# A change to a kernel

A Trainium2 kernel in raw Bass. Each change is traced through the code before it is run; then its result is given, and at the end why.

## The inputs

From the reference program:

~~~python
D_MODEL = 1024
BATCH = 1
SEQ = 512
DEPTH = 2
GRID_W = 64
CTX_LEN = 256
MIX_WIDTH = D_MODEL
NA_HEADS = 6
NA_HEAD_DIM = 64
NA_WIDTH = NA_HEADS * NA_HEAD_DIM
NA_WIN_H = 8
NA_WIN_W = 16
NA_QBLOCK = 16
NA_STRIP = NA_QBLOCK + NA_WIN_W
DIFF_HEADS = 4
DIFF_QK_DIM = 48
DIFF_V_DIM = 2 * DIFF_QK_DIM
DIFF_WIDTH = DIFF_HEADS * DIFF_V_DIM
DIFF_QBLOCK = 128
ROPE_BASE = 10000.0
CONV_WIDTH = MIX_WIDTH - NA_WIDTH - DIFF_WIDTH
CONV_TAPS = 31
COL_SPLITS = (NA_WIDTH, NA_WIDTH, DIFF_WIDTH, DIFF_WIDTH,
              NA_WIDTH, NA_WIDTH, DIFF_WIDTH, DIFF_WIDTH,
              CONV_WIDTH, CONV_WIDTH, CONV_WIDTH)
IN_COLS = 4 * NA_WIDTH + 4 * DIFF_WIDTH + 3 * CONV_WIDTH
EPS = 1e-6
NEG_INF = -1e30
CHUNK = 64
NORM_EPS = 1e-6
FFN_HALF = 0.5
D_FF = 2816
A_HEAD_DIM = 64
A_WIDTH = D_MODEL // 2
A_HEADS = A_WIDTH // A_HEAD_DIM
W_LORA = 64
A_LORA = 64
G_LORA = 128
GN_EPS = 64e-5
A_PROJ = 3 * A_WIDTH + W_LORA + A_LORA + G_LORA
B_WIDTH = D_MODEL // 2
B_BLOCKS = 8
def setup_inputs(seed=0):
    out = dict(first_inputs(seed))
    for name, value in second_inputs(seed + 1).items():
        if name != "x":
            out[name + "_2"] = value
    return out
def setup_inputs(seed=0):
    import zlib
    import numpy as np
    out = dict(_drawn_inputs(seed))
    spreads = {}
    factors = {'na_rpb': 8.0,
     'diff_lq1': 3.847,
     'diff_lk1': 3.18,
     'conv_b': 3.907,
     'conv_ln_b': 6.978,
     'l0_k_k_2': 34.151,
     'l0_k_a_2': 4.872,
     'l0_lnx_b_2': 5.23,
     'l0_gate_a_b_2': 8.0,
     'l0_gate_x_b_2': 8.0,
     'l0_ffn2_post_g_2': 3.397,
     'l1_ffn1_post_g_2': 3.596,
     'l1_ffn2_pre_g_2': 3.256,
     'l1_ffn2_post_g_2': 4.622,
     'l1_mix_post_g_2': 3.031}
    for name, (base, spread) in spreads.items():
        noise = np.random.default_rng([zlib.crc32(name.encode()), seed]).standard_normal(out[name].shape)
        drawn = base * np.exp(spread * noise) if base else spread * noise
        out[name] = __import__('jax').numpy.asarray(drawn.astype(out[name].dtype))
    for name, factor in factors.items():
        out[name] = (out[name] * factor).astype(out[name].dtype)
    return out
~~~

## The kernel

This version passes the check below. Parts that the changes do not touch are left out, as marked.

~~~python
import math
from contextlib import ExitStack
import numpy as np
import concourse.bass as bass
from concourse import mybir
P = 128
D = 1024
DT = D // P
T = 512
TC = 256
TA = T + TC
DEPTH = 2
# ... lines 13 to 20 left out
CONV_W, TAPS = 256, 31
PAD = TAPS // 2
CONV_TOK = PAD + T + PAD + TC + PAD
CONV_OUT = T + PAD + TC
# ... lines 25 to 30 left out
CH = 128
NCH = T // CH
# ... lines 33 to 54 left out
    at, out = 0, {}
# ... lines 56 to 60 left out
CONSTS, N_CONST = {}, 0
# ... lines 62 to 111 left out
    def sig(self, name, *event, by=1):
        if name not in self.sems:
            self.sems[name] = self.new("s_" + name)
        self.count[name] = self.count.get(name, 0) + by
        self.latest = (self.sems[name], self.count[name])
        if event:
            self.value[event] = self.latest
        return self.sems[name], by
    def also(self, *event):
        self.value[event] = self.latest
    def at(self, *event):
        return self.value[event] if self.final else (None, 0)
    def last(self):
        return self.latest
# ... lines 126 to 128 left out
    def wait_ge(self, sem, value):
        if self.final and self.reached.get(id(sem), 0) < value:
            self.reached[id(sem)] = value
            self.e.wait_ge(sem, value)
class Mute:
    def then_inc(self, sem, by):
        return self
# ... lines 136 to 139 left out
    preload_act_table_set = matmul
def build(nc, ins, out_dram):
# ... lines 142 to 145 left out
    ADD, SUB, MUL, MAX = ALU.add, ALU.subtract, ALU.mult, ALU.max
    ctx = ExitStack()
    with ctx:
# ... lines 149 to 151 left out
        sig, also, at, last = counts.sig, counts.also, counts.at, counts.last
# ... lines 153 to 164 left out
        pairs = [ctx.enter_context(nc.psum_tensor(f"banks{i}", [P, 1024], f32)) for i in range(4)]
        banks = [pairs[i // 2][:, 512 * (i % 2):512 * (i % 2) + 512] for i in range(8)]
# ... lines 167 to 169 left out
        def col(name, i=0, n=1, rows=P, base=0):
            a = COLUMNS[name][0] + i
            return par[base:base + rows, a:a + n]
        ident, ones, head_ones = C("ident"), C("ones"), C("head_ones")
# ... lines 174 to 178 left out
            def take(self, *shape, dtype=f32):
                Area.made += 1
                t = nc.alloc_sbuf_tensor_at(f"area{Area.made}", [P, *shape], dtype, offset=self.at)
                self.at += 4 * int(np.prod(shape))
                self.at += -self.at % 32
                assert self.at <= self.end, (self.at - self.end) / 4
                return t[tuple(slice(None) for _ in range(len(shape) + 1))]
# ... lines 186 to 262 left out
        def mm(e, out, lhsT, rhs, first, stop):
            return e.matmul(out, lhsT, rhs, start=first, stop=stop, skip_group_check=True)
# ... lines 265 to 273 left out
        eps = const[:, CONSTS["eps"][0]:CONSTS["eps"][0] + 1]
        class Squares:
# ... lines 276 to 282 left out
            def square(self, q, e, s, j, src):
# ... lines 284 to 315 left out
            def root(self, q, e, s):
                c0, c1 = self.spans[s][1]
                rs = self.rs[:, c0:c1]
# ... lines 319 to 323 left out
        class Norm:
# ... lines 325 to 329 left out
            def each(self, s):
                c0, c1 = spans(self.total)[s]
                for j in range(DT):
                    yield s * DT + j, j, c0, c1
# ... lines 334 to 342 left out
            def act(self, q, e):
                for s in range(len(spans(self.total))):
                    for i, j, c0, c1 in self.each(s):
                        q.wait_ge(*at(self.tag, "full", i))
                        e.activation(h_hi[:, j, c0:c1], self.full[i % 3][:, 0:c1 - c0], ACT.Identity,
                                     bias=self.shift(j, s)).then_inc(*sig("h_hi", self.tag, "hi", i))
            def dve(self, q, e):
                for s in range(len(spans(self.total))):
                    q.wait_ge(*at(self.tag, "x", "rstd", s))
                    for i, j, c0, c1 in self.each(s):
                        if i >= 3:
                            q.wait_ge(*at(self.tag, "hi", i - 3))
                            q.wait_ge(*at(self.tag, "lo", i - 3))
                        e.scalar_tensor_tensor(self.full[i % 3][:, 0:c1 - c0], X(j, s), self.gain(j, s),
                                               self.squares.rs[:, c0:c1], MUL, MUL).then_inc(
                            *sig("norm_full", self.tag, "full", i))
                        if i:
                            self.lo(q, e, i - 1)
                self.lo(q, e, i)
# ... lines 362 to 382 left out
        class Unscaled:
# ... lines 384 to 393 left out
            def dve(self, q, e, j):
                q.wait_ge(*at(self.tag, "hi", j))
                e.scalar_tensor_tensor(g_lo[:, j, :], X(j, 0), self.gain(j), g_hi[:, j, :].bitcast(f32), MUL,
                                       SUB).then_inc(*sig("h_lo", self.tag, "lo", j))
# ... lines 398 to 400 left out
            def scaled(self, q):
# ... lines 402 to 419 left out
            def dve(self, q, e, s, j):
                c0, c1 = spans(self.total)[s]
                x, y = X(j, s), self.y[:, j, c0:c1]
                q.wait_ge(*at(self.tag, "y", "rstd", s))
                e.scalar_tensor_tensor(y, y, self.gain(j, s), self.squares.rs[:, c0:c1], MUL, MUL).then_inc(
                    *sig("post_step", self.tag, "step", s, j))
                q.wait_ge(*last())
                e.tensor_tensor(x, x, y, ADD).then_inc(*sig("x_new", self.tag, "x", s, j))
# ... lines 428 to 442 left out
            def dve(self, q, e):
                for i, (s, j) in enumerate(self.tiles):
                    self.add.dve(q, e, s, j)
                    if self.unscaled and j:
                        self.norm.dve(q, e, j - 1)
                if self.unscaled:
                    self.norm.dve(q, e, DT - 1)
                else:
                    self.norm.dve(q, e)
# ... lines 452 to 454 left out
        class Project:
# ... lines 456 to 460 left out
            def group(self, m, s):
# ... lines 462 to 465 left out
            def each(self):
                for m in range(len(self.pieces)):
                    for s, (c0, c1) in enumerate(spans(self.total)):
                        yield m, s, c0, c1, self.group(m, s), self.bank(m, s)
# ... lines 470 to 508 left out
        class ToTokens:
# ... lines 510 to 512 left out
            def turn(self, m, s):
                return self.first + self.p.group(m, s) - self.p.first
            def turn_back(self, q, e, m, s):
# ... lines 516 to 518 left out
                q.wait_ge(*at("evicted", self.p.group(m, s)))
                if t >= 2:
                    q.wait_ge(*at("turn evicted", t - 2))
# ... lines 522 to 532 left out
            def act(self, q, e):
                for m, s, c0, c1, u, bank in self.p.each():
# ... lines 535 to 539 left out
                    e.activation(self.ring[t % 2][0:self.p.width, 0:c1 - c0], bank, ACT.Copy).then_inc(
                        *sig("evicted_act", "evicted", u))
            def dve_scaled(self, q, e):
                groups = list(self.p.each())
                for m, s, c0, c1, u, bank in groups:
                    t = self.turn(m, s)
# ... lines 546 to 548 left out
                    e.tensor_tensor(self.ring[t % 2][0:self.p.width, 0:c1 - c0], bank, self.p.norm.rs, MUL).then_inc(
# ... lines 550 to 553 left out
            def copy(self, q, e, m, s, c0, c1, u, bank):
                w = self.p.width
                t, n = self.turn(m, s), (c1 - c0) // P
                q.wait_ge(*at("turned", t))
# ... lines 558 to 566 stand in the diff
        class ProjectOut:
            def __init__(self, tag, names_of, k_tiles, total, y, squares, ready, add=False, final=True):
                self.tag, self.k_tiles, self.total, self.y, self.squares = tag, k_tiles, total, y, squares
# ... lines 570 to 573 left out
            def group(self, m, s):
# ... lines 575 to 597 left out
            def dve(self, q, e):
                for m in range(DT):
                    for s, (c0, c1) in enumerate(spans(self.total)):
                        u = self.group(m, s)
                        yy, b = self.y[:, m, c0:c1], banks[u % 4][:, 0:c1 - c0]
                        q.wait_ge(*at("projected", u))
                        if self.add:
                            e.tensor_tensor(yy, yy, b, ADD).then_inc(*sig("evicted_dve", "evicted", u))
                        else:
                            e.tensor_copy(yy, b).then_inc(*sig("evicted_dve", "evicted", u))
            def act(self, q, e):
                for m in range(DT):
                    for n, _ in self.names[m]:
                        round_weights(q, e, n)
                    if self.final:
                        for s, (c0, c1) in enumerate(spans(self.total)):
                            q.wait_ge(*at("evicted", self.group(m, s)))
# ... lines 615 to 634 left out
            def dve(self, q, e):
                for i in range(1, len(self.tiles), 2):
                    self.lo(q, e, "z_lo_dve", i)
# ... lines 638 to 643 left out
        class Ffn:
# ... lines 645 to 670 left out
            def act(self, q, e):
                for half, (project, out) in enumerate(self.halves):
                    for m, s, c0, c1, u, bank in project.each():
                        round_weights(q, e, project.pieces[m])
                        if m % 2:
                            j = m // 2
                            sg, a = self.sg[j % 2], self.a[j % 2]
# ... lines 678 to 686 left out
            def dve(self, q, e):
                for half, (project, out) in enumerate(self.halves):
                    self.norm.scaled(q)
                    for m, s, c0, c1, u, bank in project.each():
                        j = m // 2
                        sg, a = self.sg[j % 2], self.a[j % 2]
                        q.wait_ge(*at("projected", u))
                        if m % 2 == 0:
                            if j >= 2:
                                q.wait_ge(*at(self.tag, "product", half, j - 2))
                            e.tensor_tensor(sg, bank, self.norm.rs, MUL).then_inc(*sig("evicted_dve", "evicted", u))
                            also(self.tag, "gate", half, j)
                            continue
                        if j >= 2:
                            q.wait_ge(*at(self.tag, "a", half, j - 2))
                        e.tensor_tensor(a, bank, self.norm.rs, MUL).then_inc(*sig("evicted_dve", "evicted", u))
                        q.wait_ge(*last())
                        q.wait_ge(*at(self.tag, "silu", half, j))
                        e.tensor_tensor(a, a, sg, MUL).then_inc(*sig("ffn_product", self.tag, "product", half, j))
                        q.wait_ge(*last())
                        q.wait_ge(*at(self.tag, "a hi", half, j))
                        e.tensor_tensor(self.a_lo[:, j, :], a, self.a_hi[:, j, :].bitcast(f32), SUB).then_inc(
                            *sig("a_split", self.tag, "a", half, j))
                    out.dve(q, e)
# ... lines 711 to 816 left out
        class NaStage:
# ... lines 818 to 847 left out
            def scores_pe(self, q, e, k):
                job, n, h_, tiles, local, k0, s, st, two = self.parts(k)
# ... lines 850 to 860 left out
                    mm(e, two[:, 0:T], C("turn"), flat[:, (6 - 2 * tiles[n]) * GRID_W:(14 - 2 * tiles[n]) * GRID_W],
                       True, False)
# ... lines 863 to 865 left out
            def turn_pe(self, q, e, k):
                job, n, h_, tiles, local, k0, s, st, two = self.parts(k)
# ... lines 868 to 877 left out
            def act(self, q, e):
# ... lines 879 to 889 left out
                for k in range(self.n + 2):
                    if k >= 2:
                        self.turns.copies(q, e, self.tag, k - 2, self.pt, True)
                    if k < self.n:
                        job, n, h_, tiles, local, k0, s, st, two = self.parts(k)
# ... lines 895 to 898 left out
                        e.activation(s, two[:, k0:TA], ACT.Exp, bias=st[:, 3:4], accum_out=st[:, 1:2]).then_inc(
                            *sig("na_exp", self.tag, "exp", k))
            def dve(self, q, e):
                self.v_of.dve(q, e)
                for m, s, c0, c1, u, bank in self.q_of.each():
                    q.wait_ge(*at("projected", u))
                    e.tensor_scalar(self.qT[:, m, c0:c1], bank, NA_DH ** -0.5, None, MUL).then_inc(
                        *sig("evicted_dve", "evicted", u))
                for k in range(self.n + 2):
                    if k >= 2:
                        self.turns.copies(q, e, self.tag, k - 2, self.pt, False)
                        if self.turns.ends(k - 2):
                            job, n, h_, tiles, local, *_ = self.parts(k - 2)
                            b0, c0, n_q = 64 * (h_ % 2), tiles[0] * P, len(tiles) * P
                            m = self.mix[b0:b0 + 64, h_ // 2, c0:c0 + n_q]
                            q.wait_ge(*at(self.tag, "o", job))
                            e.tensor_tensor(m, banks[7][b0:b0 + 64, 0:n_q], m, MUL).then_inc(
                                *sig("attended_dve", self.tag, "out", job))
                    if k < self.n:
                        job, n, h_, tiles, local, k0, s, st, two = self.parts(k)
                        q.wait_ge(*at(self.tag, "s", k))
                        e.reduce_max(st[:, 0:1], two[:, k0:TA], X_AXIS).then_inc(*sig("softmax"))
                        q.wait_ge(*last())
                        e.tensor_scalar(st[:, 3:4], st[:, 0:1], -1.0, None, MUL).then_inc(
                            *sig("softmax", self.tag, "max", k))
                        q.wait_ge(*at(self.tag, "exp", k))
                        e.reciprocal(st[:, 2:3], st[:, 1:2]).then_inc(*sig("softmax"))
                        q.wait_ge(*last())
                        e.tensor_scalar(s, s, st[:, 2:3], None, MUL).then_inc(*sig("softmax", self.tag, "p", k))
            def fetch_bias(self, q, e, h_):
# ... lines 929 to 935 left out
                e.tensor_tensor(rows, rows, self.mask, ADD).then_inc(*sig("na_bias", self.tag, "bias", h_))
            def pool(self, q, e):
                self.fetch_bias(q, e, 0)
                self.fetch_bias(q, e, 1)
                for project in (self.k_of, self.v_of.p, self.g_of, self.q_of):
                    for n in project.pieces:
                        rest_of_weights(q, e, n)
                local = [k for k in range(self.n) if self.parts(k)[4]]
                for h_ in range(2, NA_HEADS):
# ... lines 945 to 950 stand in the diff
                self.v = place.take(6, NA_W)
# ... lines 952 to 957 stand in the diff
                self.v_of = ToTokens(Project(names(3), P, norm, TA), self.v, self.raw)
                self.g_of = Project(names(7), DF_V, norm, total)
# ... lines 960 to 966 stand in the diff
                self.starts = {0: PAD, T: PAD + T + PAD}
                self.n_y = T if total == T else CONV_OUT
                self.rs, self.o_sb = self.raw
            def conv_parts(self):
                for i, project in enumerate(self.conv_of):
                    for m, s, c0, c1, u, bank in project.each():
                        yield project, 3 * i + m, m, s, c0, c1, u, bank
            def conv_act(self, q, e):
                k = 0
                for project, m, piece, s, c0, c1, u, bank in self.conv_parts():
                    round_weights(q, e, project.pieces[piece])
                    if 2 <= m < 4:
# ... lines 979 to 981 left out
                        e.activation(self.raw[k % 2][:, 0:c1 - c0], bank, ACT.Sigmoid).then_inc(
# ... lines 983 to 988 left out
            def conv_dve(self, q, e):
# ... lines 990 to 992 left out
                for project, m, piece, s, c0, c1, u, bank in self.conv_parts():
# ... lines 994 to 998 left out
                    elif m < 4:
                        uu = self.u[:, m - 2, a:a + n]
                        q.wait_ge(*at("evicted", u))
                        e.tensor_tensor(uu, uu, self.raw[k % 2][:, 0:n], MUL).then_inc(
# ... lines 1003 to 1011 left out
            def rot_pe(self, q, e, project, name, i, m, s):
                q.wait_ge(*at("evicted", project.group(m, s)))
# ... lines 1014 to 1017 left out
                mm(e, banks[6 + i % 2][0:96, 0:T], C("rot", 96), self.raw[i % 2][0:96], True, True).then_inc(
                    *sig("rotated", self.tag, name, "rot", i))
            def rope_pe(self, q, e, project, name):
                todo = list(self.rotated(project))
                groups = [(m, s) for m, s, *_ in project.each()]
                def behind(q, e, m, s):
                    i = groups.index((m, s))
# ... lines 1025 to 1030 stand in the diff
                        self.rot_pe(q, e, project, name, *r)
            def rope_act(self, q, e, project, name, dst):
                which = {(m, s): i for i, m, s in self.rotated(project)}
                if name == "k":
                    q.wait_ge(*at(self.tag, "glu", 2 * len(spans(self.total)) - 1))
# ... lines 1036 to 1053 stand in the diff
                        q.wait_ge(*at(self.tag, name, "rope", i - 2))
                    elif name == "q":
# ... lines 1056 to 1061 stand in the diff
                    for i, m, s in self.rotated(project):
                        if project.pieces[m] != n:
                            continue
                        d = dst[0:96, m, 0:T]
                        q.wait_ge(*at("evicted", project.group(m, s)))
                        e.tensor_tensor(d, self.raw[i % 2][0:96], C("cos", 96), MUL).then_inc(
                            *sig("rope", self.tag, name, "cos", i))
                        q.wait_ge(*last())
                        q.wait_ge(*at(self.tag, name, "sin", i))
                        e.tensor_tensor(d, d, self.tmp[i % 2][0:96], ADD).then_inc(
                            *sig("rope", self.tag, name, "rope", i))
            def parts(self, k):
                job, n = self.turns.steps[k]
                h_, tiles, local = self.jobs[job]
# ... lines 1076 to 1079 left out
            def pe(self, q, e):
# ... lines 1081 to 1085 left out
                self.rope_pe(q, e, self.q_of, "q")
                for project in (self.k_of, self.g_of, self.q_of):
                    for m, s, c0, c1, u, bank in project.each():
# ... lines 1089 to 1096 left out
                self.merge_pe(q, e, len(self.jobs) - 1)
                if self.other is not None:
                    q.wait_ge(*at(self.tag, "o root", len(self.jobs) - 1))
# ... lines 1100 to 1106 stand in the diff
                q.wait_ge(*at(self.tag, "q2", h_))
                for w, (qq, kk) in enumerate(((self.qd[0:48, h_], self.kd[0:48, h_]),
                                              (self.q2[0:96], self.kd[0:96, h_]))):
# ... lines 1110 to 1113 left out
                    mm(e, pairs[w][:, T:TA], qq[:, c], kk[:, T:TA], True, True).then_inc(
                        *sig("diff_scores", self.tag, "s", k, w))
                if self.other is not None and k < 24:
                    done = [i for i in range(k - 1) if self.turns.ends(i)]
                    if len(done) > 1:
                        q.wait_ge(*at(self.tag, "o root", len(done) - 2))
# ... lines 1120 to 1133 left out
            def merge_pe(self, q, e, job):
                n_q = len(self.jobs[job][1]) * P
                q.wait_ge(*at(self.tag, "o square", job))
# ... lines 1137 to 1140 left out
                mm(e, banks[6][0:96, 0:n_q], ones[0:96, 0:96], self.tmp[0][0:96, 0:n_q], True, True).then_inc(
                    *sig("diff_sum", self.tag, "o sum", job))
            def merge_act(self, q, e, job, half):
                n_q = len(self.jobs[job][1]) * P
                if half == 0:
                    q.wait_ge(*at(self.tag, "o copied", job))
                    if job:
                        q.wait_ge(*at(self.tag, "o sum", job - 1))
                    e.activation(self.tmp[0][0:96, 0:n_q], self.o_sb[0:96, 0:n_q], ACT.Square).then_inc(
                        *sig("diff_square", self.tag, "o square", job))
                eps = const[0:96, CONSTS["eps"][0]:CONSTS["eps"][0] + 1]
                q.wait_ge(*at(self.tag, "o sum", job))
                if job:
                    q.wait_ge(*at(self.tag, "merged", job - 1))
                e.activation(self.rs[0:96, 0:n_q], banks[6][0:96, 0:n_q], ACT.Sqrt, scale=1.0 / DF_V, bias=eps).then_inc(
                    *sig("diff_root", self.tag, "o root", job))
            def merge_dve(self, q, e, job):
                h_, tiles, local = self.jobs[job]
                c0, n_q = tiles[0] * P, len(tiles) * P
                rs = self.rs[0:96, 0:n_q]
                q.wait_ge(*at(self.tag, "o root", job))
                e.reciprocal(rs, rs).then_inc(*sig("diff_merge"))
                q.wait_ge(*last())
                e.scalar_tensor_tensor(rs, self.o_sb[0:96, 0:n_q], lam_cols[self.l][0:96, 0:1], rs, MUL, MUL).then_inc(
                    *sig("diff_merge", self.tag, "o scaled", job))
                q.wait_ge(*last())
                m = self.mix[0:96, 3 + h_, c0:c0 + n_q]
                e.tensor_tensor(m, rs, m, MUL).then_inc(*sig("diff_merge", self.tag, "merged", job))
            def act(self, q, e):
                self.conv_act(q, e)
                self.rope_act(q, e, self.k_of, "k", self.kd)
                for i in (2, 3):
                    q.wait_ge(*at(self.tag, "k", "rot", i))
                    q.wait_ge(*at(self.tag, "k", "cos", i))
                self.v_of.act(q, e)
                for m, s, c0, c1, u, bank in self.g_of.each():
                    round_weights(q, e, self.g_of.pieces[m])
                    q.wait_ge(*at("projected", u))
# ... lines 1179 to 1184 stand in the diff
                for k in range(self.n + 2):
                    if k >= 2:
                        self.turns.copies(q, e, self.tag, k - 2, self.pt, True)
                        if self.turns.ends(k - 2):
                            job = self.turns.steps[k - 2][0]
                            if job:
                                self.merge_act(q, e, job - 1, 0)
                                q.wait_ge(*at(self.tag, "o scaled", job - 1))
                            n_q = len(self.jobs[job][1]) * P
                            q.wait_ge(*at(self.tag, "o", job))
                            e.activation(self.o_sb[0:96, 0:n_q], banks[7][0:96, 0:n_q], ACT.Copy).then_inc(
                                *sig("diff_o", self.tag, "o copied", job))
                    if k < self.n:
                        job, n, h_, tiles, local, k0, dst, sts = self.parts(k)
                        before = self.turns.before(k)
                        for w in range(2):
                            q.wait_ge(*at(self.tag, "max", k, w))
                            if w == 0 and before is not None:
                                q.wait_ge(*at("turned", self.turns.of[before][-1][0]))
                            e.activation(dst[w], pairs[w][:, k0:TA], ACT.Exp, scale=scale, bias=sts[w][:, 3:4],
                                         accum_out=sts[w][:, 1:2]).then_inc(*sig("diff_exp", self.tag, "exp", k, w))
# ... lines 1206 to 1212 stand in the diff
                        yy, uu = self.y[:, m, 0:self.n_y], self.u[:, m, k:k + self.n_y]
                        w = col(f"conv_w{self.l}", m * TAPS + k)
                        if k == 0:
                            e.tensor_scalar(yy, uu, w, col(f"conv_b{self.l}", m), MUL, ADD).then_inc(
                                *sig("taps", self.tag, "tap", m, 0))
                        else:
                            q.wait_ge(*at(self.tag, "tap", m, k - 1))
                            e.scalar_tensor_tensor(yy, uu, w, yy, MUL, ADD).then_inc(*sig("taps", self.tag, "tap", m, k))
# ... lines 1221 to 1237 stand in the diff
                        self.turns.copies(q, e, self.tag, k - 2, self.pt, False)
                        if self.turns.ends(k - 2) and self.turns.steps[k - 2][0]:
                            self.merge_dve(q, e, self.turns.steps[k - 2][0] - 1)
                    if k >= self.n:
                        continue
                    job, n, h_, tiles, local, k0, (s1, s2), sts = self.parts(k)
                    if local and n == 0:
# ... lines 1245 to 1247 left out
                        e.tensor_scalar(self.q2[0:96, 0:self.total], self.qd[0:96, h_, 0:self.total], half, None,
                                        MUL).then_inc(*sig("diff_q2", self.tag, "q2", h_))
                    for w in range(2):
                        st = sts[w]
                        q.wait_ge(*at(self.tag, "s", k, w))
                        e.reduce_max(st[:, 0:1], pairs[w][:, k0:TA], X_AXIS).then_inc(*sig("softmax"))
# ... lines 1254 to 1261 stand in the diff
                    e.tensor_scalar(s1, s1, sts[0][:, 2:3], None, MUL).then_inc(*sig("softmax"))
                    e.tensor_tensor(sts[1][:, 3:4], sts[1][:, 2:3], lam_col[:, 3:4], MUL).then_inc(*sig("softmax"))
                    q.wait_ge(*last())
                    e.scalar_tensor_tensor(s1, s2, sts[1][:, 3:4], s1, MUL, ADD).then_inc(
                        *sig("softmax", self.tag, "p", k))
# ... lines 1267 to 1279 stand in the diff
                        rest_of_weights(q, e, n)
                self.rope_pool(q, e, self.k_of, "k", self.kd)
                self.v_of.pool(q, e)
                for n in self.g_of.pieces:
                    rest_of_weights(q, e, n)
                self.rope_pool(q, e, self.q_of, "q", self.qd)
# ... lines 1286 to 1334 stand in the diff
                        e.tensor_tensor(mx, self.y[:, m, a:a + w], mx, MUL).then_inc(*sig("ln_dve"))
        class FirstLayer:
            def __init__(self, l, total, x_event, mod, other):
                self.l, self.total, self.mod, self.tag = l, total, mod, f"layer{l}"
                base = Area(mod_end)
                mix = base.take(9, TA)
                self.norm = Norm(self.tag, TA, lambda j, s: gs[l][:, j, s:s + 1], lambda j, s: mods[l][:, j, s:s + 1],
                                 x_event, Area(mod_end + 4 * 3 * TA))
# ... lines 1343 to 1395 left out
            def dve(self, q, e):
                self.na.dve(q, e)
                fence(q, e, "dve", self.tag + " na")
                self.late.dve(q, e)
                fence(q, e, "dve", self.tag + " late")
                self.split.dve(q, e)
                self.out.dve(q, e)
# ... lines 1403 to 1425 left out
            def dve(self, q, e):
                self.split.dve(q, e)
                self.out.dve(q, e)
# ... lines 1429 to 1431 left out
        class EvenMixer:
# ... lines 1433 to 1542 left out
            def pe(self, q, e):
# ... lines 1544 to 1548 left out
                beside = self.rglru_pe(q, e)
# ... lines 1550 to 1718 left out
            def act(self, q, e):
# ... lines 1720 to 1724 left out
                beside = self.rglru_act(q, e)
# ... lines 1726 to 1733 left out
            def before_act(self, q, e):
# ... lines 1735 to 1758 left out
                for p in range(4):
# ... lines 1760 to 1763 left out
                    e.activation(dec[:, :, 1:CH + 1], self.by_chunk(self.wt[:, p, :]), ACT.Exp,
                                 scale=-math.exp(-0.5)).then_inc(*sig("rwkv_step", self.tag, "decay", p))
# ... lines 1766 to 1791 left out
            def after_act(self, q, e):
                eps = const[:, CONSTS["eps"][0] + 1:CONSTS["eps"][0] + 2]
# ... lines 1794 to 1833 left out
            def dve(self, q, e):
# ... lines 1835 to 1852 left out
                beside = self.rglru_dve(q, e)
# ... lines 1854 to 1887 left out
            def decays_dve(self, q, e, p):
# ... lines 1889 to 1893 left out
                each = inv_mid.rearrange("p (c n) -> p c n", n=1).broadcast_to((P, NCH, CH + 1))
# ... lines 1895 to 1984 left out
                    e.scalar_tensor_tensor(self.y_at(p), self.bank("mean", p), -1.0 / HD, self.y_at(p), MUL, ADD).then_inc(
                        *sig("rwkv_dve", self.tag, "left", "mean", p))
# ... lines 1987 to 2214 left out
            def dve(self, q, e):
                self.norm.scaled(q)
                for m, s, c0, c1, u, bank in self.qk_of.each():
                    q.wait_ge(*at("projected", u))
                    e.scalar_tensor_tensor(self.qk[:, m, :], bank, HD ** -0.5 if m < 8 else 1.0, self.norm.rs, MUL,
                                           MUL).then_inc(*sig("evicted_dve", "evicted", u))
                self.v_of.dve_scaled(q, e)
                for m, s, c0, c1, u, bank in self.v_of.p.each():
                    q.wait_ge(*at("evicted", u))
                for n in range(SB_HEADS + 2):
                    if n < SB_HEADS:
                        self.scores_dve(q, e, n)
                    if n >= 2:
                        h = n - 2
                        b0 = 64 * (h % 2)
                        q.wait_ge(*at(self.tag, "values", h))
                        e.tensor_copy(self.o_t[b0:b0 + 64, h // 2, :], banks[6 + h % 2][b0:b0 + 64, :]).then_inc(
                            *sig("sb_o", self.tag, "o", h))
                fence(q, e, "dve", self.tag + " o")
                self.out.dve(q, e)
# ... lines 2235 to 2357 left out
def constants():
# ... lines 2359 to 2361 left out
        at, n = CONSTS[name]
# ... lines 2363 to 2367 left out
    rot = np.zeros((96, 96), f)
# ... lines 2369 to 2375 left out
    put("eps", np.tile(np.array([[EPS, GN_EPS]], f), (P, 1)))
# ... lines 2377 to 2405 left out
    I = {k: np.asarray(v) for k, v in inp.items()}
# ... lines 2407 to 2411 left out
        at, n = COLUMNS[name]
# ... lines 2413 to 2429 left out
        for g, at in IN_PIECE.items():
# ... lines 2431 to 2478 left out
    at = 0
# ... lines 2480 to 2496 left out
~~~

## The check

Each version is built for the chip and then run in the instruction-level simulator with its race detector on. The run must end, and the outputs must be finite and agree with the reference within bounds. A version can fail by a data race, a semaphore race, a deadlock, NaN or inf, wrong values, a read of memory that it has not written, or a refusal by the build. The simulator fills memory that was never written with NaN and refuses most reads of bytes that still belong to an earlier tile.

## Change 1, to the kernel above

~~~diff
--- before.py
+++ after.py
@@ -558,9 +558,11 @@
                 e.tensor_copy(self.v[:, c0 // P:c1 // P, m * w:(m + 1) * w],
                               banks[4 + t % 2][:, 0:n * w].rearrange("p (q w) -> p q w", q=n)).then_inc(
                     *sig("turn_evicted_dve", "turn evicted", t))
-            def dve(self, q, e):
-                for group in self.p.each():
+            def dve(self, q, e, beside=None):
+                for i, group in enumerate(self.p.each()):
                     self.copy(q, e, *group)
+                    if beside is not None:
+                        beside(i)
             def pool(self, q, e):
                 for n in self.p.pieces:
                     rest_of_weights(q, e, n)
@@ -945,6 +947,7 @@
                     q.wait_ge(*at(self.tag, "s", local[4 * (h_ - 2) + 3]))
                     self.fetch_bias(q, e, h_)
         class LateStage:
+            TAPS_EACH = 4
             def __init__(self, l, total, place, mix, norm, other):
                 self.l, self.total, self.mix, self.other, self.tag = l, total, mix, other, f"late{l}"
                 self.kd, self.qd = place.take(4, TA), place.take(4, TA)
@@ -952,6 +955,8 @@
                 self.u = place.take(2, CONV_TOK)
                 self.raw = [place.take(T) for _ in range(2)]
                 self.tmp = [place.take(T) for _ in range(2)]
+                self.y = place.take(2, CONV_OUT)
+                self.ln_sq = [place.take(T) for _ in range(2)]
                 names = lambda g: [(f"w_in{l}", i) for i in IN_PIECE[g]]
                 self.conv_of = [Project(names(8), P, norm, total), Project(names(9), P, norm, total)]
                 self.k_of = Project(names(2), DF_V, norm, TA)
@@ -960,7 +965,10 @@
                 self.q_of = Project(names(6), DF_V, norm, total)
                 place = Area(h_at)
                 self.p1, self.p2 = place.take(4, TA), [place.take(TA) for _ in range(2)]
-                self.pt, self.q2, self.y = place.take(6, T), place.take(TA), place.take(2, CONV_OUT)
+                self.pt, self.q2 = place.take(6, T), place.take(TA)
+                two = total == TA
+                self.ln_at = {"mean": 1, "sum": (4, 6), "square": (2, 5), "root": (5, 7)} if two else {
+                    "mean": 0, "sum": (2,), "square": (1,), "root": (3,)}
                 self.jobs = all_jobs(DF_HEADS, total)
                 self.turns = Turns(self.jobs)
                 self.n = len(self.turns.steps)
@@ -1025,6 +1033,8 @@
                     for r in todo:
                         if i and r[1:] == groups[i - 1]:
                             self.rot_pe(q, e, project, name, *r)
+                    if name == "q":
+                        self.ln_pe(q, e, i)
                 project.pe(q, e, behind)
                 for r in todo:
                     if r[1:] == groups[-1]:
@@ -1036,18 +1046,20 @@
                 else:
                     for m, s, *_ in list(self.v_of.p.each())[-2:]:
                         q.wait_ge(*at("turned", self.v_of.turn(m, s)))
-                for m, s, c0, c1, u, bank in project.each():
+                for g, (m, s, c0, c1, u, bank) in enumerate(project.each()):
                     round_weights(q, e, project.pieces[m])
                     q.wait_ge(*at("projected", u))
                     if c0 >= T:
                         e.activation(dst[0:96, m, c0:c1], bank, ACT.Copy).then_inc(*sig("evicted_act", "evicted", u))
-                        continue
-                    i = which[m, s]
-                    if i >= 2:
-                        q.wait_ge(*at(self.tag, name, "rot", i - 2))
-                        q.wait_ge(*at(self.tag, name, "cos", i - 2))
-                    e.activation(self.raw[i % 2][0:96], bank, ACT.Copy).then_inc(*sig("evicted_act", "evicted", u))
-            def rope_dve(self, q, e, project, name):
+                    else:
+                        i = which[m, s]
+                        if i >= 2:
+                            q.wait_ge(*at(self.tag, name, "rot", i - 2))
+                            q.wait_ge(*at(self.tag, name, "cos", i - 2))
+                        e.activation(self.raw[i % 2][0:96], bank, ACT.Copy).then_inc(*sig("evicted_act", "evicted", u))
+                    if name == "q":
+                        self.ln_act(q, e, g)
+            def rope_dve(self, q, e, project, name, beside):
                 for i, m, s in self.rotated(project):
                     q.wait_ge(*at(self.tag, name, "rot", i))
                     if i >= 2:
@@ -1056,6 +1068,7 @@
                         q.wait_ge(*at(self.tag, "k", "rope", 3))
                     e.tensor_tensor(self.tmp[i % 2][0:96], banks[6 + i % 2][0:96, 0:T], C("sin", 96), MUL).then_inc(
                         *sig("rope_sin", self.tag, name, "sin", i))
+                    beside(i)
             def rope_pool(self, q, e, project, name, dst):
                 for n in project.pieces:
                     rest_of_weights(q, e, n)
@@ -1100,7 +1113,6 @@
                     for c in range(self.n, 24):
                         self.other.pe_piece(q, e, c)
                     self.other.pe_lambda(q, e)
-                self.ln_pe(q, e)
             def scores_pe(self, q, e, k):
                 job, n, h_, tiles, local, k0, dst, sts = self.parts(k)
                 c = slice(tiles[n] * P, (tiles[n] + 1) * P)
@@ -1179,6 +1191,7 @@
                     e.activation(self.mix[0:96, 3 + m, c0:c1], bank, ACT.Silu).then_inc(
                         *sig("evicted_act", "evicted", u))
                 self.rope_act(q, e, self.q_of, "q", self.qd)
+                self.ln_silu(q, e)
                 if self.other is not None:
                     self.other.act_cond(q, e)
                 scale = DF_QK ** -0.5
@@ -1206,7 +1219,6 @@
                 self.merge_act(q, e, len(self.jobs) - 1, 0)
                 if self.other is not None:
                     self.other.act_lambda(q, e)
-                self.ln_act(q, e)
             def taps(self, q, e):
                 for k in range(TAPS):
                     for m in range(2):
@@ -1221,17 +1233,21 @@
                         yield
             def dve(self, q, e):
                 self.conv_dve(q, e)
-                self.rope_dve(q, e, self.k_of, "k")
-                self.v_of.dve(q, e)
-                self.rope_dve(q, e, self.q_of, "q")
+                taps = self.taps(q, e)
+                def some_taps(n):
+                    for _ in range(self.TAPS_EACH):
+                        next(taps, None)
+                self.rope_dve(q, e, self.k_of, "k", some_taps)
+                self.v_of.dve(q, e, some_taps)
+                for _ in taps:
+                    pass
+                self.rope_dve(q, e, self.q_of, "q", lambda i: self.ln_dve(q, e, i))
                 for project in (self.k_of, self.g_of, self.q_of):
                     for m, s, c0, c1, u, bank in project.each():
                         q.wait_ge(*at("evicted", u))
                 for name in "kq":
                     q.wait_ge(*at(self.tag, name, "rope", 3))
                 scale = DF_QK ** -0.5
-                taps = self.taps(q, e)
-                n_taps = -(-TAPS // self.n)
                 lam_col = lam_cols[self.l]
                 for k in range(self.n + 2):
                     if k >= 2:
@@ -1254,8 +1270,6 @@
                         q.wait_ge(*last())
                         e.tensor_scalar(st[:, 3:4], st[:, 0:1], -scale, None, MUL).then_inc(
                             *sig("softmax", self.tag, "max", k, w))
-                        for _ in range(n_taps):
-                            next(taps, None)
                         q.wait_ge(*at(self.tag, "exp", k, w))
                         e.reciprocal(st[:, 2:3], st[:, 1:2]).then_inc(*sig("softmax", self.tag, "sums", k, w))
                     q.wait_ge(*last())
@@ -1267,13 +1281,11 @@
                     if self.other is not None and k < 24:
                         self.other.dve_piece(q, e, k)
                 self.merge_dve(q, e, len(self.jobs) - 1)
+                self.ln_gated(q, e)
                 if self.other is not None:
                     for c in range(self.n, 24):
                         self.other.dve_piece(q, e, c)
                     self.other.dve_finish(q, e)
-                for _ in taps:
-                    pass
-                self.ln_dve(q, e)
             def pool(self, q, e):
                 for project in self.conv_of:
                     for n in project.pieces:
@@ -1286,49 +1298,70 @@
             def ln_parts(self):
                 for s, (c0, c1) in enumerate(spans(self.total)):
                     yield s, c0, c1, c1 - c0, 0 if c0 == 0 else T + PAD
-            def ln_pe(self, q, e):
+            def ln_squares(self, s, w):
+                return [self.ln_sq[m][:, 0:w] if s == 0 else self.ln_sq[1][:, m * TC:m * TC + w] for m in range(2)]
+            def ln_root(self, s, w):
+                return self.ln_sq[s][:, 0:w]
+            def ln_pe(self, q, e, g):
                 for s, c0, c1, w, a in self.ln_parts():
-                    if s == 0:
-                        q.wait_ge(*at(self.tag, "tap", 0, TAPS - 1))
-                        q.wait_ge(*at(self.tag, "tap", 1, TAPS - 1))
-                        q.wait_ge(*at(self.tag, "o root", len(self.jobs) - 1))
-                    for m in range(2):
-                        t = mm(e, banks[4][:, 0:w], ones, self.y[:, m, a:a + w], m == 0, m == 1)
-                    t.then_inc(*sig("ln_mm", self.tag, "ln mean", s))
-                    for m in range(2):
-                        q.wait_ge(*at(self.tag, "ln square", s, m))
-                        mm(e, banks[5][:, 0:w], ones, self.tmp[m][:, 0:w], m == 0, m == 1).then_inc(
-                            *sig("ln_mm", self.tag, "ln sum", s, m))
-            def ln_act(self, q, e):
+                    if g == self.ln_at["mean"]:
+                        for m in range(2):
+                            q.wait_ge(*at(self.tag, "tap", m, TAPS - 1))
+                            if m == 0:
+                                for t in (-1, -2):
+                                    mg, sg, *_ = list(self.v_of.p.each())[t]
+                                    q.wait_ge(*at("turn evicted", self.v_of.turn(mg, sg)))
+                            t = mm(e, banks[4 + s][:, 0:w], ones, self.y[:, m, a:a + w], m == 0, m == 1)
+                        t.then_inc(*sig("ln_mm", self.tag, "ln mean", s))
+                    if g == self.ln_at["sum"][s]:
+                        q.wait_ge(*at(self.tag, "ln centred", s, 1))
+                        for m in range(2):
+                            q.wait_ge(*at(self.tag, "ln square", s, m))
+                            mm(e, banks[4 + s][:, 0:w], ones, self.ln_squares(s, w)[m], m == 0, m == 1).then_inc(
+                                *sig("ln_mm", self.tag, "ln sum", s, m))
+            def ln_act(self, q, e, g):
                 eps = const[:, CONSTS["eps"][0]:CONSTS["eps"][0] + 1]
                 for s, c0, c1, w, a in self.ln_parts():
-                    for m in range(2):
-                        q.wait_ge(*at(self.tag, "ln centred", s, m))
-                        e.activation(self.tmp[m][:, 0:w], self.y[:, m, a:a + w], ACT.Square).then_inc(
-                            *sig("ln_act", self.tag, "ln square", s, m))
-                    q.wait_ge(*at(self.tag, "ln sum", s, 1))
-                    e.activation(self.rs[:, 0:w], banks[5][:, 0:w], ACT.Sqrt, scale=1.0 / CONV_W, bias=eps).then_inc(
-                        *sig("ln_act", self.tag, "ln root", s))
+                    if g == self.ln_at["root"][s]:
+                        rs = self.ln_root(s, w)
+                        if s == 0:
+                            e.preload_act_table_set("natural_log_exp_and_others")
+                        q.wait_ge(*at(self.tag, "ln sum", s, 1))
+                        e.activation(rs, banks[4 + s][:, 0:w], ACT.Ln, scale=1.0 / CONV_W, bias=eps).then_inc(
+                            *sig("ln_act"))
+                        q.wait_ge(*last())
+                        e.activation(rs, rs, ACT.Exp, scale=-0.5).then_inc(*sig("ln_act", self.tag, "ln root", s))
+                    if g == self.ln_at["square"][s]:
+                        for m in range(2):
+                            q.wait_ge(*at(self.tag, "ln centred", s, m))
+                            if s:
+                                q.wait_ge(*at(self.tag, "ln sum", 0, 1))
+                            e.activation(self.ln_squares(s, w)[m], self.y[:, m, a:a + w], ACT.Square).then_inc(
+                                *sig("ln_act", self.tag, "ln square", s, m))
+            def ln_silu(self, q, e):
+                for s, c0, c1, w, a in self.ln_parts():
                     for m in range(2):
                         yy = self.y[:, m, a:a + w]
                         q.wait_ge(*at(self.tag, "ln scaled", s, m))
                         e.activation(yy, yy, ACT.Silu, bias=col(f"ln_b{self.l}", m)).then_inc(
                             *sig("ln_act", self.tag, "ln silu", s, m))
-            def ln_dve(self, q, e):
+            def ln_dve(self, q, e, i):
                 for s, c0, c1, w, a in self.ln_parts():
-                    rs = self.rs[:, 0:w]
-                    q.wait_ge(*at(self.tag, "ln mean", s))
-                    for m in range(2):
-                        yy = self.y[:, m, a:a + w]
-                        e.scalar_tensor_tensor(yy, banks[4][:, 0:w], -1.0 / CONV_W, yy, MUL, ADD).then_inc(
-                            *sig("ln_dve", self.tag, "ln centred", s, m))
-                    q.wait_ge(*at(self.tag, "ln root", s))
-                    e.reciprocal(rs, rs).then_inc(*sig("ln_dve"))
-                    q.wait_ge(*last())
-                    for m in range(2):
-                        yy = self.y[:, m, a:a + w]
-                        e.scalar_tensor_tensor(yy, yy, col(f"ln_g{self.l}", m), rs, MUL, MUL).then_inc(
-                            *sig("ln_dve", self.tag, "ln scaled", s, m))
+                    if i == (1 if self.total == TA else 0):
+                        q.wait_ge(*at(self.tag, "ln mean", s))
+                        for m in range(2):
+                            yy = self.y[:, m, a:a + w]
+                            e.scalar_tensor_tensor(yy, banks[4 + s][:, 0:w], -1.0 / CONV_W, yy, MUL, ADD).then_inc(
+                                *sig("ln_dve", self.tag, "ln centred", s, m))
+                    if i == 3:
+                        q.wait_ge(*at(self.tag, "ln root", s))
+                        for m in range(2):
+                            yy = self.y[:, m, a:a + w]
+                            q.wait_ge(*at(self.tag, "ln centred", s, m))
+                            e.scalar_tensor_tensor(yy, yy, col(f"ln_g{self.l}", m), self.ln_root(s, w), MUL,
+                                                   MUL).then_inc(*sig("ln_dve", self.tag, "ln scaled", s, m))
+            def ln_gated(self, q, e):
+                for s, c0, c1, w, a in self.ln_parts():
                     for m in range(2):
                         mx = self.mix[:, 7 + m, c0:c1]
                         q.wait_ge(*at(self.tag, "ln silu", s, m))
~~~

### Trace

1. Hunks in order.
   - `ToTokens.dve` gains `beside(i)`.
   - `TAPS_EACH = 4` is added.
   - `self.y` (2×783 fp32) and `ln_sq` (2×512 fp32) are taken from `place`; `y` leaves `Area(h_at)`, and `ln_at` is added.
   - `rope_pe` calls `ln_pe(q, e, i)` for "q". `rope_act` turns its `continue` into an `else` and calls `ln_act`. `rope_dve` calls `beside(i)`.
   - `pe`, `act` and `dve` drop the trailing norm. `ln_silu` follows the q rope, and `ln_gated` follows the last merge.
   - Taps move from the softmax loop to the k rope and v copies.
   - The `ln_*` functions use banks 4 and 5, `ln_sq`, and the semaphores ln_mm, ln_act and ln_dve.

2. Memory. `y` needs 2·783·4 = 6264 bytes, padded to 6272, and `ln_sq` 4096, about 10.4 KB more in `place`. Its end is not printed, so no total can be formed; `take` asserts on overflow. At `h_at`, `y` was the last take, so `p1`, `p2`, `pt` and `q2` keep their addresses. Leaving that area matters, since taps now run while projections may still read the normalised input there.

3. Does the first tap read a finished `u`? `tensor_scalar(yy, uu, ...)` has no wait of its own. The first `beside(0)` follows `q.wait_ge(*at(self.tag, name, "rot", i))` for k, i = 0. That rotation waits for ACT's eviction into `raw`, which ACT issues only after `q.wait_ge(*at(self.tag, "glu", 2 * len(spans(self.total)) - 1))`. With two spans that is glu 3, the last; with one, glu 1, also the last. The order glu, ACT, PE, tap is held by semaphores. How `u`'s pads are filled is left out.

4. Are all 62 taps issued before use? The k rope gives 4·4 = 16. The v copies have 3 pieces × 2 spans = 6 groups, so 24, making 40; `for _ in taps: pass` issues the other 22. Each tap k > 0 waits for tap k-1 of its own m. PE's mean waits for tap 30 of both m. Drained before the q rope, the taps depend on nothing that PE does after the mean.

5. Banks 4 and 5 still hold v transposes (`banks[4 + t % 2]`). The mean waits for "turn evicted" of the last two v groups, one in each bank, before either `mm`. The `t` reused for the matmul is assigned after that loop. Rotations use 6 and 7. Projection banks are in left-out lines.

6. Two-span schedule, q groups 0 to 7, rotations from groups 0, 2, 4, 6 issued behind 1, 3, 5, 7.
   - PE behind 1: rot 0, then means for s = 0 (bank 4) and s = 1 (bank 5).
   - DVE i = 1: after rot 1 it waits for each mean and centres both spans.
   - ACT at group 2: evicts i = 1, then waits for centred(0, m). Can that be circular? Rot 1 needs group 3 projected, which is piece 1, whose weights ACT rounded before blocking. Group 3's bank would, with four projection banks, be freed by an earlier group. So rot 1 runs, DVE centres and ACT squares. `behind` appears to run with its own group; the body of `Project.pe` is left out.
   - PE behind 4: sum s = 0, after centred(0,1) and both squares.
   - ACT at 5: root 0, then squares of s = 1. PE behind 6: sum s = 1. ACT at 7: root 1.
   - DVE i = 3 needs rot 3, behind group 7, then both roots. Of the norm's steps, group 7's projection needs only sum 1 issued, which needs ACT's work at 5. No cycle.

7. One-span schedule, groups 0 to 3.
   - PE behind 0 does the mean; behind 1, rot 0.
   - DVE i = 0 centres after rot 0. ACT at 1 squares after evicting group 1; rot 0 needs only groups 0 and 1, so ACT is released.
   - PE behind 2 does rot 1 and the sum. ACT at 3 first waits for rot 1 and cos 1, then takes the root.
   - DVE i = 3 waits for rot 3 and the root. This order closes too.

8. `ln_sq` reuse. Squares of s = 0 fill `ln_sq[0]` and `ln_sq[1]`. Root 0 overwrites `ln_sq[0]` only after "ln sum", 0, 1, the later of PE's two sums. Squares of s = 1 occupy the halves 0:256 and 256:512 of `ln_sq[1]`, guarded by `q.wait_ge(*at(self.tag, "ln sum", 0, 1))`. Root 1 overwrites columns 0:256 after sum (1,1). Root 0 survives untouched until DVE reads it.

9. PSUM turnover. The sum reuses bank 4+s after centred(s,1), whose count includes DVE's m = 0 read. ACT's `Ln` reads after sum (s,1). Attention could reuse banks 4 and 5 for transposes: those need softmax results, which DVE issues after "ln root" for both spans, so ACT's read has finished. The Trainium skill says a first matmul clears has_written over its bank and quadrants; separate spans sit in separate banks, and each sum begins with `m == 0` as start.

10. `y` in place. Centring follows PE's mean read. Scaling follows root, hence the sum, hence ACT's square reads, and it waits for its own centring. `ln_silu` waits for scaled, `ln_gated` for silu. The slice for s = 1 starts at 527, width 256, ending at 783 exactly. The gate in `mix` was evicted by ACT long before; DVE has since waited on later ACT evictions.

11. Arithmetic. Ln(sum/256 + eps), then Exp with scale -0.5, is the reciprocal root, so the dropped `reciprocal` is right. `q.wait_ge(*last())` separates the two. The Trainium skill says natural_log_exp_and_others holds both functions. `preload_act_table_set` is already a method name in `Mute`; the form of its argument elsewhere is left out. In `rope_act`, the `else` keeps the old branches.

12. Removed waits. The "o root" wait before bank 4 belonged to the norm's late place; the norm's root is no longer in `rs`, which shares `raw`, but in `ln_sq`. `merge_dve` keeps its own waits. `NaStage` calls `self.v_of.dve(q, e)` with `beside` None.

13. No printed line gives a fault. The riskiest access is PE's mean into banks 4 and 5 amid the q projections, closed by the two "turn evicted" waits; the tightest ordering is ACT's square at group 2, released by rot 1. Among what is left over are the unseen end of `place` and the body of `Project.pe`. The forecast is a pass.

Verdict before the run: it passes the check (chance of passing: 79 in 100).

### Result

The version passed the check. It also gave the right result on a Trainium2 chip.

## Why change 1 passed

A near version failed with a data race:

~~~text
PsumBankConflict: PSUM bank conflict (core 0): PE WRITE(banks2) and the earlier DVE READ(banks2) both use PSUM bank 4, partitions 0-31, and nothing orders them: the earlier instruction is DVE instruction #353 and engine PE is only synchronized with DVE instructions through #352.
[cut]
~~~

From that version to this one:

~~~diff
--- before.py
+++ after.py
@@ -1315,4 +1315,5 @@
                         t.then_inc(*sig("ln_mm", self.tag, "ln mean", s))
                     if g == self.ln_at["sum"][s]:
+                        q.wait_ge(*at(self.tag, "ln centred", s, 1))
                         for m in range(2):
                             q.wait_ge(*at(self.tag, "ln square", s, m))
~~~

The sum's first matmul writes `banks[4 + s]`, the bank that both centring instructions on DVE read. In the near version PE waited only for `at(self.tag, "ln square", s, m)`. For m = 0 that square implies that ACT waited for "ln centred", s, 0, so PE knew of the first DVE read only. The second, for m = 1, could still be reading when `mm(..., m == 0, m == 1)` wrote.

The message fits: PE writes `banks2` (bank 4 is in pair 2, so s = 0), the unordered read is DVE #353, and PE knew DVE through #352. Very likely #352 and #353 are centred(0, 0) and centred(0, 1); the message gives only numbers.

This version's `q.wait_ge(*at(self.tag, "ln centred", s, 1))` makes PE wait for both reads, because the increments sit on one DVE semaphore and the later count covers the earlier. The deciding rule comes from the message and the Trainium skill's PSUM page: two engines on one bank and quadrant must be ordered by semaphores, since the hardware does not arbitrate. No chip result is shown for the near version; this one gave the right result on chip.

The trace in hindsight. The forecast was right. Step 9 decided it: "The sum reuses bank 4+s after centred(s,1), whose count includes DVE's m = 0 read" names the wait that the near version lacked.

Step 6 has one false phrase: the sum for s = 0 comes "after centred(0,1) and both squares". The part about centred(0,1) holds, but of the squares the m = 0 matmul waits for (0,0) only; square (0,1) gates only m = 1. That gap made the extra wait necessary. Step 13 ranks PE's mean into banks 4 and 5, closed by the "turn evicted" waits, as the riskiest access and does not name the sum's write.

The result settles doubts that rested on left-out lines, among them the end of `place` (step 2), the pads of `u` (step 3), and the body of `Project.pe` (steps 6 and 13).

To carry over. When a matmul reuses a PSUM bank that another engine reads in several instructions, check that the first matmul waits for the last of those reads, not for a later product of the first one only.
